# A change to a kernel

A Trainium2 kernel in Tile. Each change is traced through the code before it is run; then its result is given, and at the end why.

## The inputs

From the reference program:

~~~python
D_MODEL = 1024
BATCH = 1
SEQ = 256
DEPTH = 2
GRID_W = 64
CTX_LEN = 256
NA_HEADS = 8
HEAD_DIM = 64
NA_WIDTH = NA_HEADS * HEAD_DIM
WIN_H_MAX = 8
WIN_W = 16
QBLK_W = 16
KBLK_W = QBLK_W + WIN_W
ROPE_THETA = 100.0
HY_WIDTH = 512
HY_ORDER = 2
HY_SHORT = 3
HY_BANDS = 16
HY_EMB = 1 + 2 * HY_BANDS
HY_FILTER_HIDDEN = 64
HY_SIN_FREQ = 1.0
HY_MAX_DECAY = math.log(1e-2) / 0.3
HY_MIN_DECAY = math.log(1e-2) / 1.5
N_BRANCH = 2
IN_COLS = 3 * NA_WIDTH + (HY_ORDER + 1) * HY_WIDTH + N_BRANCH * D_MODEL
N_GROUPS = 4
EXPERTS_PER_GROUP = 8
N_EXPERTS = N_GROUPS * EXPERTS_PER_GROUP
TOP_K = 2
D_EXPERT = 256
EPS = 1e-6
F32 = jnp.float32
kernel_name = 'hybrid_natten_hyena_hmoe_block'
_drawn_inputs = setup_inputs
def setup_inputs(seed: int = 0) -> dict:
    key = jax.random.key(seed)
    ks = list(jax.random.split(key, 40))
    cnt = [0]
    def nrm(shape, scale):
        k = ks[cnt[0]]
        cnt[0] += 1
        return scale * jax.random.normal(k, shape, F32)
    D = D_MODEL
    G, E, F = N_GROUPS, EXPERTS_PER_GROUP, D_EXPERT
    return {
        'x': nrm((BATCH, SEQ, D), 1.0),
        'c': nrm((BATCH, D), 1.0),
        'ctx': nrm((BATCH, CTX_LEN, D), 1.0),
        'c_ctx': nrm((D,), 1.0),
        'ada_w': nrm((DEPTH, D, 6 * D), 0.5 * D ** -0.5),
        'ada_b': nrm((DEPTH, 6 * D), 0.02),
        'norm_mix': 1.0 + nrm((DEPTH, D), 0.05),
        'norm_ffn': 1.0 + nrm((DEPTH, D), 0.05),
        'w_in': nrm((DEPTH, D, IN_COLS), D ** -0.5),
        'q_norm': 1.0 + nrm((DEPTH, HEAD_DIM), 0.05),
        'k_norm': 1.0 + nrm((DEPTH, HEAD_DIM), 0.05),
        'rpb': nrm((DEPTH, NA_HEADS, 2 * WIN_H_MAX - 1, 2 * WIN_W - 1), 0.1),
        'short_w': nrm((DEPTH, HY_SHORT, (HY_ORDER + 1) * HY_WIDTH), 0.5),
        'short_b': nrm((DEPTH, (HY_ORDER + 1) * HY_WIDTH), 0.02),
        'flt_w1': nrm((DEPTH, HY_EMB, HY_FILTER_HIDDEN), HY_EMB ** -0.5),
        'flt_b1': nrm((DEPTH, HY_FILTER_HIDDEN), 0.1),
        'flt_w2': nrm((DEPTH, HY_FILTER_HIDDEN, HY_FILTER_HIDDEN), HY_FILTER_HIDDEN ** -0.5),
        'flt_b2': nrm((DEPTH, HY_FILTER_HIDDEN), 0.1),
        'flt_w3': nrm((DEPTH, HY_FILTER_HIDDEN, 2 * HY_ORDER * HY_WIDTH), HY_FILTER_HIDDEN ** -0.5),
        'hy_skip': nrm((DEPTH, HY_ORDER, HY_WIDTH), 1.0),
        'w_br_a': nrm((DEPTH, NA_WIDTH, D), NA_WIDTH ** -0.5),
        'w_br_b': nrm((DEPTH, HY_WIDTH, D), HY_WIDTH ** -0.5),
        'w_out': nrm((DEPTH, D, D), D ** -0.5),
        'w_group': nrm((DEPTH, D, G), D ** -0.5),
        'b_group': nrm((DEPTH, G), 0.01),
        'w_router': nrm((DEPTH, D, G * E), D ** -0.5),
        'b_router': nrm((DEPTH, G * E), 0.01),
        'moe_w1': nrm((DEPTH, G, E, D, F), D ** -0.5),
        'moe_w3': nrm((DEPTH, G, E, D, F), D ** -0.5),
        'moe_w2': nrm((DEPTH, G, E, F, D), F ** -0.5),
    }
def setup_inputs(seed=0):
    import zlib
    import numpy as np
    out = dict(_drawn_inputs(seed))
    spreads = {}
    factors = {'q_norm': 8.0,
     'k_norm': 8.0,
     'rpb': 23.03,
     'short_b': 6.476,
     'flt_b1': 5.444,
     'flt_b2': 4.581,
     'b_group': 7.448,
     'b_router': 5.667}
    for name, (base, spread) in spreads.items():
        noise = np.random.default_rng([zlib.crc32(name.encode()), seed]).standard_normal(out[name].shape)
        drawn = base * np.exp(spread * noise) if base else spread * noise
        out[name] = jnp.asarray(drawn.astype(out[name].dtype))
    for name, factor in factors.items():
        out[name] = (out[name] * factor).astype(out[name].dtype)
    return out
~~~

## The kernel

This version passes the check below. Parts that the changes do not touch are left out, as marked.

~~~python
import math
from contextlib import ExitStack
import numpy as np
import concourse.bass as bass
import concourse.tile as tile
from concourse import mybir
from concourse.bass import ds
F32 = mybir.dt.float32
F32R = mybir.dt.float32r
BF16 = mybir.dt.bfloat16
I32 = mybir.dt.int32
AF = mybir.ActivationFunctionType
ALU = mybir.AluOpType
AX = mybir.AxisListType
P = 128
D = 1024
KC = 8
NH = 8
NEG = -1.0e30
EPS = 1e-6
CAP = 64
# ... lines 22 to 44 left out
def _constants():
    cst = np.zeros((P, 720), np.float32)
# ... lines 47 to 66 left out
    tt = (t.astype(np.float32) / np.float32(255)).astype(np.float32)
# ... lines 68 to 78 left out
    dcy = np.stack([dec, decb], 0).reshape(2, P, 2, 512).transpose(1, 0, 2, 3).reshape(P, 2048).copy()
# ... lines 80 to 82 left out
    return dict(cst=cst, fmain=fmain, gtab=gtab, zt=zt, dcy=dcy, iotr=iotr)
def _pack(inp):
# ... lines 85 to 87 left out
    cc = np.zeros((P, KC, 32), np.float32)
# ... lines 89 to 110 left out
    sw = np.concatenate([f["short_w"], f["short_b"][:, None, :]], 1)
# ... lines 112 to 120 left out
    flt = np.zeros((2, 2, 64, 258 + 1024), np.float32)
# ... lines 122 to 127 left out
    flt = flt.reshape(2, P, 258 + 1024)
# ... lines 129 to 134 left out
    ws = np.clip(qc - 8, 0, 48)
# ... lines 136 to 141 left out
class Prog:
    def __init__(self, ctx, tc, a, out, dbg=None, stop=None):
        self.tc, self.nc, self.a, self.out, self.dbg, self.stop = tc, tc.nc, a, out, dbg or {}, stop
        nc = self.nc
        self.sp = ctx.enter_context(tc.tile_pool(name="slots", bufs=1))
        self.tp = ctx.enter_context(tc.tile_pool(name="tmp", bufs=1))
        self.cp = ctx.enter_context(tc.tile_pool(name="cst", bufs=1))
        self.pp = ctx.enter_context(tc.tile_pool(name="ps", bufs=1, space=bass.MemoryType.PSUM))
        self.dp = ctx.enter_context(tc.tile_pool(name="dr", bufs=1, space=bass.MemoryType.DRAM))
# ... lines 151 to 156 left out
    def S(self, k, shape, dt=F32, name="s"):
        return self.sp.tile(shape, dt, tag=f"s{k}", name=self.nm(name))
    def T4(self, shape, dt=F32, name="t4"):
        return self.tp.tile(shape, dt, tag="t4", bufs=2, name=self.nm(name))
    def T2(self, shape, dt=F32, name="t2"):
        return self.tp.tile(shape, dt, tag="t2", bufs=4, name=self.nm(name))
    def TH(self, shape, dt=F32, name="th"):
        return self.tp.tile(shape, dt, tag="th", bufs=2, name=self.nm(name))
    def M2(self, shape, dt=F32, name="m2"):
        return self.tp.tile(shape, dt, tag="m2", bufs=2, name=self.nm(name))
    def st(self, shape, tag, bufs=2, dt=F32):
        return self.cp.tile(shape, dt, tag=tag, bufs=bufs, name=self.nm(tag))
    def ps(self, tag, shape=None, dt=F32):
        banks = self.banks[tag]
        k = banks[self.pi.get(tag, 0) % len(banks)]
        self.pi[tag] = self.pi.get(tag, 0) + 1
        return self.pp.tile(shape or [P, 512], dt, tag=f"p{k}", name=self.nm("p" + tag))
    def load(self, k, ap, shape, name="w", dt=F32):
        t = self.S(k, [P, 2048], dt, name)
        self.nc.sync.dma_start(t, ap)
        if len(shape) == 3:
            return t.rearrange("p (a b) -> p a b", a=shape[1])
        if len(shape) == 4:
            return t.rearrange("p (a b c) -> p a b c", a=shape[1], b=shape[2])
        return t
    def tt(self, out, a, b, op, eng=None):
        (eng or self.nc.vector).tensor_tensor(out=out, in0=a, in1=b, op=op)
    def act(self, out, in_, func=AF.Copy, **kw):
        self.nc.scalar.activation(out, in_, func, **kw)
    def split(self, hi, lo, src, eng=None, act_hi=True):
# ... lines 187 to 199 left out
    def rsq(self, out, in_, n, shape):
        nc = self.nc
        t = self.st(shape, "rsq", 2)
        nc.vector.tensor_scalar(out=t, in0=in_, scalar1=1.0 / n, scalar2=EPS, op0=ALU.mult, op1=ALU.add)
# ... lines 204 to 208 left out
    def build(self):
        nc, a = self.nc, self.a
        self.filter_hidden()
        cst = self.cp.tile([P, 592], F32, name="cst")
        nc.sync.dma_start(cst, a["cst"][:, 0:592])
        up = self.M2([P, P], name="up")
        nc.sync.dma_start(up, a["cst"][:, 592:720])
        self.ident = cst[:, 0:128]
        self.ones = cst[:, 128:256]
        self.iota = cst[:, 256:320]
        self.cos = cst[:, 320:448].rearrange("p (q d) -> p q d", q=2)
        self.sin = cst[:, 448:576].rearrange("p (q d) -> p q d", q=2)
        self.cst = cst
        self.sums = [self.dp.tile([2 * n * P, D], F32, name=f"ybuf{n}") for n in (4, 2)]
        self.rows = [self.dp.tile([n * P, D], F32, name=f"h2d{n}") for n in (4, 2)]
        self.mh = self.cp.tile([P, 32], F32, name="mh")
        nc.vector.memset(self.mh, -0.5)
        self.ub = self.cp.tile([P, 256], BF16, name="ub")
        nc.vector.tensor_copy(self.ub[:, 0:P], cst[:, 128:256])
        nc.vector.tensor_copy(self.ub[:, P : 2 * P], up)
        self.idr = self.cp.tile([P, P], F32R, name="idr")
        nc.vector.tensor_copy(self.idr, cst[:, 0:128])
        self.cc = self.cp.tile([P, KC, 32], F32, tag="cc", name="cc")
        nc.sync.dma_start(self.cc, a["cc"].rearrange("p (k m) -> p k m", k=KC))
        self.act(self.cc, self.cc, AF.Silu)
        self.e0 = self.cp.tile([P, 32], F32, name="e0")
        nc.vector.memset(self.e0, 0.0)
        nc.vector.memset(self.e0[:, 0:1], 1.0)
        self.modd = self.dp.tile([2, 4, 2, D], F32, name="modd")
        self.CM = [self.cp.tile([P, 2, 2, KC], F32, name=f"CM{l}") for l in range(2)]
        self.AB = [self.cp.tile([P, 2, 2, KC], F32, name=f"AB{l}") for l in range(2)]
        self.nmix = self.cp.tile([P, 2, KC], F32, name="nmix")
        nc.sync.dma_start(self.nmix, a["nmix"])
        self.pend_ada = []
        for l in range(2):
            for g in range(3):
                for kc in range(KC if 3 * l + g < 4 else 0):
                    self.pend_ada.append((l, g, kc))
# ... lines 247 to 253 stand in the diff
            if self.stop and self.stop.endswith(str(l)):
                return
    def ada_step(self, slot):
        nc = self.nc
# ... lines 258 to 260 left out
        w = self.load(slot, self.a["ada"][3 * l + g, kc], [P, 2048], "ada")
        if kc == 0:
            self.ada_ps = self.ps("D")
            self.ada_md = self.M2([P, 512], name="md")
            nc.sync.dma_start(self.ada_md, self.a["adab"][l, g])
        for j in range(4):
            nc.tensor.matmul(
                self.ada_ps[32 * j : 32 * j + 32, :], self.cc[:, kc, :], w[:, 512 * j : 512 * j + 512],
# ... lines 269 to 272 left out
    def ada_sums(self, n, slots, ka):
# ... lines 274 to 280 left out
        for half in range(2):
            w = self.load(slots[half], self.a["adaj"][g - 1, j, half], [P, 4, 512], "ada")
            for k4 in range(4):
                c = self.cc[:, 4 * half + k4, 0:1]
# ... lines 285 to 289 left out
            self.ada_ps = self.ps("D")
# ... lines 291 to 294 left out
    def ada_finish(self, l, g):
# ... lines 296 to 299 left out
            pt = self.ps("D", [P, 4, P])
# ... lines 301 to 308 left out
        else:
# ... lines 310 to 314 left out
            pt = self.ps("D", [P, 4, P])
# ... lines 316 to 319 left out
                nc.vector.tensor_copy(self.CM[l][:, 2 - g, s, :].rearrange("p (j b) -> p j b", j=2),
                                      v[:, 2:4, :, s] if g == 1 else v[:, 0:2, :, s])
            for j in range(4):
# ... lines 323 to 329 stand in the diff
            self.split(wsp[:, 0], wsp[:, 1], ws[n // 2][:, :, n % 2 * P : n % 2 * P + P])
            parts.append(wsp)
        return ws, parts
    def bcast(self, l, pidx, k, ns):
        t = self.T4([P, 1, D], name="bc") if k is None else self.S(k, [P, 2, D], name="bc")
        for s in range(ns):
            self.nc.sync.dma_start(t[:, s, :], self.modd[l, pidx, s : s + 1, :].partition_broadcast(P)[:, 0, :])
        return t
    def layer(self, l):
        nc, a = self.nc, self.a
        full = l == 0
        nt = 4 if full else 2
        ns = nt // 2
        nw = nt * P
        prm = self.st([P, 176], "prm", 1)
# ... lines 345 to 351 stand in the diff
            return wslots[(wi[0] - 1) % len(wslots)]
        aring, ai = [6, 7, 8, 9, 12, 4, 5], [0]
        def aslot():
            ai[0] += 1
            return aring[(ai[0] - 1) % len(aring)]
        def wsslot():
            wsi[0] += 1
            return wss[(wsi[0] - 1) % len(wss)]
# ... lines 360 to 369 left out
        def head(tiles):
            i0, n = tiles[0], len(tiles)
            for i in tiles:
# ... lines 373 to 375 left out
                x_ = xs[i // 2][:, i % 2, :]
                if full:
                    rs = self.st([P, 1], "rs", 4)
                    ss = self.st([P, 2], "ss", 4)
                    j = self.T4([P, D], name="sqj")
                    self.act(j, x_, AF.Square, accum_out=ss[:, 0:1])
# ... lines 382 to 384 left out
                nc.vector.tensor_scalar(out=xn[i // 2][:, i % 2, :], in0=x_, scalar1=rs, scalar2=None, op0=ALU.mult)
            for kc in range(KC):
# ... lines 387 to 392 left out
                for s in range(i0 // 2, i0 // 2 + n // 2):
                    b = 2 * s - i0
                    self.act(hf[:, b : b + 2, :], pt[:, b : b + 2, :], AF.Identity,
                             scale=self.AB[l][:, 0, s, kc : kc + 1], bias=self.AB[l][:, 1, s, kc : kc + 1])
                h_, l_ = hpart(kc, i0 * P, (i0 + n) * P)
                self.split(h_, l_, hf.rearrange("p i t -> p (i t)"), act_hi=False)
        if full:
            head([0, 1, 2, 3])
# ... lines 401 to 410 stand in the diff
            else:
                wsp = self.S(wsslot(), [P, 2, KC, P], F32R, name="wsp")
                (self.wsplit if full or wsi[0] > 6 else self.split)(wsp[:, 0], wsp[:, 1], w[:, :, mt * P : mt * P + P])
# ... lines 414 to 419 left out
            x1 = self.S(12, [P, 4, 512], name="x1")
            x2 = self.S(13, [P, 4, 512], name="x2")
        else:
# ... lines 423 to 433 stand in the diff
            for i in range(nt):
                nc.tensor.transpose(tr[:, i, :], uq[:, i // 2, i % 2, :], self.ident)
            cs = slice((m % 4) * P, (m % 4) * P + P)
# ... lines 437 to 442 left out
        for c in range(6):
            if not full and c < 2:
                w = self.early[0][c]
            else:
                w = self.load(wslot(), a["win"][l, 6 + c], [P, KC, 256], "win")
            for mt in range(2):
# ... lines 449 to 452 left out
                u = self.TH([P, nw], name="u") if m < 8 else x2[:, m - 8, :]
                self.act(u, pt, AF.Identity, scale=sw[:, m, 1:2], bias=sw[:, m, 3:4])
                pv_, uv = pt.rearrange("p (s t) -> p s t", s=ns), u.rearrange("p (s t) -> p s t", s=ns)
                nc.vector.scalar_tensor_tensor(out=uv[:, :, 1:256], in0=pv_[:, :, 0:255], scalar=sw[:, m, 0:1],
                                               in1=uv[:, :, 1:256], op0=ALU.mult, op1=ALU.add)
                nc.vector.scalar_tensor_tensor(out=uv[:, :, 0:255], in0=pv_[:, :, 1:256], scalar=sw[:, m, 2:3],
                                               in1=uv[:, :, 0:255], op0=ALU.mult, op1=ALU.add)
                if m < 8:
# ... lines 461 to 470 stand in the diff
            wss[:] = [7, 8]
            wslots[:] = [4, 5]
            aring[:] = [6, 9]
# ... lines 474 to 477 left out
        def qkv():
            for c in (4, 5, 2, 3, 0, 1):
                w = self.load(wslot(), a["win"][l, c], [P, KC, 256], "win")
                ntq = nt if c < 2 else 4
                pts = [self.ps("A", [P, 256]) for i in range(ntq)]
                for half in range(2):
# ... lines 484 to 493 left out
                    yield
                for _ in range(2 if full else 0):
# ... lines 496 to 498 left out
        if full:
            ft = self.ft
        else:
            ft = self.load_ft(20)
        gshape = [P, 2, 2, 2, P]
        gt = self.S(19, gshape, F32R, name="gt") if full else self.T4(gshape, F32R, name="gt")
# ... lines 505 to 509 left out
        def conv_freq(zin, H):
# ... lines 511 to 513 left out
            for j in range(2):
                Z = []
                for s4 in (j, 2 + j):
                    pz = self.ps("B")
                    for r in range(2):
                        self.mm3(pz, (ft[:, 0, r, s4, :], ft[:, 1, r, s4, :]), (zin[:, 0, r, :], zin[:, 1, r, :]),
                                 r == 0, r == 1)
                    Z.append(pz)
# ... lines 522 to 545 left out
                pz = self.ps("C")
# ... lines 547 to 559 left out
                pz = self.ps("B", [P, 2, P])
# ... lines 561 to 571 left out
        for _ in qkv_steps:
# ... lines 573 to 598 left out
            pt = self.ps("D", [P, 4, P])
# ... lines 600 to 602 left out
        for which, raw in ((1, kraw), (0, qraw)):
            for i in range(nt if which == 0 else 4):
# ... lines 605 to 613 left out
                if i < 2:
                    c1 = self.T2([P, NH, 64], name="c1")
                    c2 = self.T2([P, NH, 64], name="c2")
# ... lines 617 to 676 left out
            pt = self.ps("D", [P, 4, P])
# ... lines 678 to 683 left out
                pv = self.ps("C", [P, 256])
# ... lines 685 to 687 left out
                    sc = [self.ps("B") for _ in range(2)]
# ... lines 689 to 732 left out
        for br in (1, 0):
            for half in range(2):
                w = self.load(wslot(), a["wbr"][l, br, half], [P, 4, 512], "wbr")
                for g2 in range(2):
                    wsp = self.S(wsslot(), [P, 2, 4, 256], F32R, name="wsp")
                    self.wsplit(wsp[:, 0], wsp[:, 1], w[:, :, g2 * 256 : g2 * 256 + 256])
                    for mm in range(2):
# ... lines 740 to 753 left out
                        if br == 0:
                            self.tt(g_, g_, sg(8 + m), ALU.add)
                            yh, yl = yy(m)
                            self.act(yh, g_, scale=0.5)
                            nc.vector.scalar_tensor_tensor(out=yl, in0=g_, scalar=0.5, in1=yh.bitcast(F32),
                                                           op0=ALU.mult, op1=ALU.subtract)
        V = nc.vector
# ... lines 761 to 772 left out
        for s in range(ns):
            self.tt(wrs[:, s], wr, self.CM[l][:, 1, s, :].unsqueeze(2).to_broadcast([P, KC, 36]), ALU.mult)
            pb = self.ps("C", [P, 36])
# ... lines 776 to 778 left out
            self.tt(wrs[:, s], wr, self.CM[l][:, 0, s, :].unsqueeze(2).to_broadcast([P, KC, 36]), ALU.mult)
        g1b = self.bcast(l, 0, 16 if full else None, ns)
        if full:
            xm = self.load_x(14, 15)
# ... lines 783 to 795 stand in the diff
                for kk in range(2):
                    yh, yl = yy(2 * k + kk)
                    self.mm3(pts[i], (yh[:, i * P : i * P + P], yl[:, i * P : i * P + P]),
                             (wsp[:, 0, kk, :], wsp[:, 1, kk, :]), 2 * k + kk == 0, 2 * k + kk == 7)
# ... lines 800 to 803 left out
            for kh in range(2):
                w = self.load(wslot(), a["wout"][l, half, kh], [P, 4, 512], "wout")
                for k2 in range(2):
                    wsp = self.S(wsslot(), [P, 2, 2, 512], F32R, name="wsp")
                    self.wsplit(wsp[:, 0], wsp[:, 1], w[:, 2 * k2 : 2 * k2 + 2, :])
                    wsps.append(wsp)
                    for i in range(0 if half else nt):
                        mms(i, 2 * kh + k2, wsp)
            for i in range(nt):
                for k in range(4 if half else 0):
                    mms(i, k, wsps[k])
                x_ = xm[i // 2][:, i % 2, hs]
                xg = self.T2([P, 512], name="xg")
                self.tt(xg, pts[i], g1b[:, i // 2, hs], ALU.mult)
                self.tt(x_, x_, xg, ALU.add)
                pt = self.ps("B", [P, 4, P])
                for k4 in range(4):
                    nc.tensor.transpose(pt[:, k4, :], x_[:, k4 * P : k4 * P + P], self.ident)
                xt = self.T2([P, 4, P], name="xmT")
                self.act(xt, pt)
                pl = self.ps("C", [P, 36])
# ... lines 825 to 828 left out
                else:
                    V.tensor_copy(lg[:, i, :], pl)
                self.act(xg, x_, AF.Square, accum_out=ssq[i][:, half : half + 1])
        for i in range(nt):
            self.tap("xm", xm[i // 2][:, i % 2, :], (l, i))
        if self.stop == f"merge{l}":
            return
        self.moe(l, nt, ns, xm, ssq, rtr, lg, bb)
    def load_x(self, *slots):
        xs = []
        for j, k in enumerate(slots):
# ... lines 840 to 842 left out
            xs.append(t)
        return xs
    def load_ft(self, k):
        ft = self.S(k, [P, 2, 2, 4, P], F32R, name="ft")
        self.nc.gpsimd.dma_start(ft, self.a["fmain"].rearrange("p (x r k q) -> p x r k q", x=2, r=2, k=4))
        return ft
    def sin_reduced(self, dst, src):
        nc = self.nc
        t = self.T2([P, 256], name="sr")
        c1, c2 = 6.28125, 2.0 * math.pi - 6.28125
# ... lines 853 to 855 left out
        nc.vector.scalar_tensor_tensor(out=src, in0=t, scalar=-c2, in1=src, op0=ALU.mult, op1=ALU.add)
        nc.vector.tensor_scalar(out=src, in0=src, scalar1=math.pi, scalar2=-math.pi, op0=ALU.min, op1=ALU.max)
        self.act(dst, src, AF.Sin)
# ... lines 859 to 866 stand in the diff
        for l in range(2):
            sc = fl[:, 896 * l : 896 * l + 896]
            nc.sync.dma_start(sc[:, 0:258], a["flt"][l, :, 0:258])
            hid = []
            for n in range(2):
                ph = self.ps("B", [P, 256])
                lhs = sc[0:33, 0:128] if n == 0 else sc[0:64, 128:256]
                nc.tensor.matmul(ph, lhs, zt[0:33, :] if n == 0 else hid[0][0:64, :], start=True, stop=True)
                ar = self.TH([P, 256], name="ar")
                nc.vector.tensor_scalar(out=ar, in0=ph, scalar1=sc[:, 256 + n : 257 + n], scalar2=None, op0=ALU.add)
# ... lines 877 to 897 stand in the diff
        for r in range(2):
            hfb = []
            for d in range(2):
                ph = self.ps(pB)
                hf = slice(64 * d, 64 * d + 64)
                nc.tensor.matmul(ph, hid[hf, r * P : r * P + P], w3[hf, o * 512 : o * 512 + 512], start=True, stop=True)
                hx = self.T2([P, 512], name="hx")
                self.tt(hx, ph, dcy[:, d, r, :], ALU.mult)
                hfb.append(hx)
            for q, op in ((0, ALU.add), (1, ALU.subtract)):
# ... lines 908 to 910 left out
            ab = self.TH([P, 512], name="ab")
# ... lines 912 to 915 left out
            abs_.append(ab)
            nc.tensor.matmul(pn, self.ones, ab, start=r == 0, stop=r == 1)
        sk = skb[:, o * 512 : o * 512 + 512]
        nc.vector.scalar_tensor_tensor(out=sk, in0=pn, scalar=EPS, in1=sk, op0=ALU.add, op1=ALU.mult)
        pcn = self.ps(pC, [P, 4])
        for cm in range(4):
# ... lines 922 to 930 stand in the diff
                pz = self.ps(pA)
                for r in range(2):
                    self.mm3(pz, (ft[:, 0, r, 2 * q + j, :], ft[:, 1, r, 2 * q + j, :]),
# ... lines 934 to 939 left out
    def moe(self, l, nt, ns, xm, ssq, rtr, lg, bb):
        nc, a = self.nc, self.a
        full = l == 0
        sy0, sy1 = (17, 18) if full else (10, 13)
        if full:
            sc2b = self.bcast(l, 2, sy0, ns)
            sh2b = self.bcast(l, 1, sy1, ns)
        else:
            b2 = self.S(sy0, [P, 2, D], name="bc")
            for s in range(2):
                nc.sync.dma_start(b2[:, s, :], self.modd[l, 2 - s, 0:1, :].partition_broadcast(P)[:, 0, :])
            sc2b, sh2b = b2[:, 0:1, :], b2[:, 1:2, :]
        rss = []
        for i in range(nt):
            self.tt(ssq[i][:, 0:1], ssq[i][:, 0:1], ssq[i][:, 1:2], ALU.add)
            rs = self.st([P, 1], "rs", 4)
            self.rsq(rs, ssq[i][:, 0:1], D, [P, 1])
            rss.append(rs)
            nc.vector.scalar_tensor_tensor(out=lg[:, i, :], in0=lg[:, i, :], scalar=rs, in1=bb[:, i // 2, :],
                                           op0=ALU.mult, op1=ALU.add)
        V = nc.vector
# ... lines 961 to 970 left out
        def first_max(src, w, tag):
            mx = st3(1, "m" + tag)
            V.tensor_reduce(out=mx, in_=src, axis=AX.X, op=ALU.max)
            oh = st3(w, "o" + tag)
            self.tt(oh, src, mx.to_broadcast([P, nt, w]), ALU.is_equal)
            rv = st3(w, "r" + tag)
            self.tt(rv, oh, self.rev[:, 0:w].unsqueeze(1).to_broadcast([P, nt, w]), ALU.mult)
            m2 = st3(1, "n" + tag)
            V.tensor_reduce(out=m2, in_=rv, axis=AX.X, op=ALU.max)
            self.tt(oh, rv, m2.to_broadcast([P, nt, w]), ALU.is_equal)
            return oh, mx
        rev = scr[:, 1168:1200] if full else scr[:, 712:744]
        V.tensor_scalar(out=rev, in0=iot[:, 0:32], scalar1=-1.0, scalar2=64.0, op0=ALU.mult, op1=ALU.add)
# ... lines 984 to 986 left out
        V.tensor_scalar(out=pen, in0=goh, scalar1=-NEG, scalar2=NEG, op0=ALU.mult, op1=ALU.add)
        em = st3(32, "em")
        self.tt(em.rearrange("p i (g e) -> p i g e", g=4), el.rearrange("p i (g e) -> p i g e", g=4),
                pen.unsqueeze(3).to_broadcast([P, nt, 4, 8]), ALU.add)
        o1, m1 = first_max(em, 32, "a")
        V.scalar_tensor_tensor(out=em, in0=o1, scalar=2.0 * NEG, in1=em, op0=ALU.mult, op1=ALU.add)
        o2, m2 = first_max(em, 32, "b")
        sel = st3(32, "sel")
        selb = self.cp.tile([P, 4, 32], BF16, tag="selb", bufs=1, name=self.nm("selb"))
        self.tt(selb[:, 0:nt, :], o1, o2, ALU.add)
        self.tt(sel, o1, o2, ALU.add)
# ... lines 998 to 1007 stand in the diff
            for j in range(i + 1):
                nc.tensor.matmul(pq[:, i, :], up_b if j == i else ones_b, selb[:, j, :], start=j == 0, stop=j == i)
# ... lines 1010 to 1026 stand in the diff
        xts = (1, 17) if full else (1, 0)
        def onehot(q):
            pq = self.T2([P, nt, 4, CAP], BF16, name="pq")
# ... lines 1030 to 1057 stand in the diff
            z["xg"] = xg = self.S(xgs[q % 2], [P, 2, D], name="xg")
            if q < 2:
                nc.gpsimd.memset(xg, 0.0)
            for j in range(2):
# ... lines 1062 to 1069 stand in the diff
        self.act(ge, ge, AF.Exp)
        gp = st3(1, "gp")
        V.tensor_reduce(out=gp, in_=ge, axis=AX.X, op=ALU.add)
        V.reciprocal(gp, gp)
        ex = st3(1, "ex")
        self.tt(ex, m2, m1, ALU.subtract)
        self.act(ex, ex, AF.Exp)
        dn = st3(1, "dn")
        V.tensor_scalar(out=dn, in0=ex, scalar1=1.0, scalar2=None, op0=ALU.add)
        V.reciprocal(dn, dn)
        w1_ = st3(1, "w1")
        self.tt(w1_, gp, dn, ALU.mult)
        w2_ = st3(1, "w2")
        self.tt(w2_, w1_, ex, ALU.mult)
        cw = st3(32, "cw")
        c2 = st3(32, "c2")
# ... lines 1086 to 1097 stand in the diff
        cwd = self.dp.tile([P, nt, NEXP], F32, name=self.nm("cwd"))
        nc.sync.dma_start(posd, pos[:, 0:nt, :])
        nc.sync.dma_start(cwd, cw)
        pc = self.ps("C", [P, 32])
        for i in range(nt):
            nc.tensor.matmul(pc, ones_b, selb[:, i, :], start=i == 0, stop=i == nt - 1)
        mxc = self.st([P, 1], "mxc", 1)
        V.tensor_reduce(out=mxc, in_=pc, axis=AX.X, op=ALU.max)
        mi = self.cp.tile([P, 1], I32, tag="mi", bufs=1, name=self.nm("mi"))
        V.tensor_scalar(out=mxc, in0=mxc, scalar1=-1.0, scalar2=None, op0=ALU.add)
        V.tensor_copy(mi, mxc)
# ... lines 1109 to 1117 stand in the diff
            for j in range(2):
                for kp in range(2):
                    px = self.ps("G", [P, 4, P])
                    for k4 in range(4):
# ... lines 1122 to 1125 left out
        def spread(q):
            z = quads[q]
            z["PT"] = []
            for j in range(2):
                d = self.st([P, 2 * nt], "dt", 2)
                V.tensor_scalar(out=d, in0=self.cst[:, 576 : 576 + 2 * nt], scalar1=-1.0, scalar2=z["w4"][:, 0, j : j + 1],
                                op0=ALU.mult, op1=ALU.add)
                t = self.T2([P, 4, P], F32R, name="PT")
                self.tt(t.rearrange("p i (b s) -> p (i b) s", b=2)[:, 0 : 2 * nt, :], d.unsqueeze(2).to_broadcast([P, 2 * nt, CAP]),
                        iot.unsqueeze(1).to_broadcast([P, 2 * nt, CAP]), ALU.is_equal)
                z["PT"].append(t)
        def scatter(Y, gi, j):
            nc.gpsimd.indirect_dma_start(out=ybuf[:, :], out_offset=bass.IndirectOffsetOnAxis(ap=gi[:, 1, j : j + 1], axis=0),
                                         in_=Y, in_offset=None, bounds_check=2 * nt * P - 1, oob_is_err=False)
        def collect():
# ... lines 1141 to 1144 left out
            for i in range(nt):
                yt = [self.T4([P, D], name="yt") for _ in range(2)] if i % 2 or not full else [yr[:, 0, :], yr[:, 1, :]]
                for k in range(2):
                    nc.gpsimd.dma_start(yt[k], ybuf[(k * nt + i) * P : (k * nt + i) * P + P, :])
                ya, x_ = yt[0], xm[i // 2][:, i % 2, :]
                self.tt(ya, ya, yt[1], ALU.add, nc.gpsimd)
                self.tt(ya, ya, g2[:, i // 2, :], ALU.mult)
                self.tt(x_, x_, ya, ALU.add)
        ssn = [self.st([P, 2], "ss", 4) for _ in range(nt if full else 0)]
        rsn = [self.st([P, 1], "rs", 4) for _ in range(nt if full else 0)]
        def residual(i, half, y, q=8):
            hs = slice(half * 512, half * 512 + 512)
            x_, g_ = xm[i // 2][:, i % 2, hs], g2[:, i // 2, hs]
            if not full:
                ya = self.M2([P, 512], name="xg")
                self.tt(ya, y, g_, ALU.mult)
                self.tt(x_, x_, ya, ALU.add)
                return
            if i > 1 and (q == 7 or y is None):
                if not rest:
                    rest.append(self.S(21, [P, 2, D], name="rest"))
                ya = rest[0][:, i % 2, hs]
            else:
                ya = (self.T4 if half else self.M2)([P, 512], name="xg")
            if y is not None:
                self.tt(ya, y, g_, ALU.mult)
            if q != 7 or i < 2:
                self.tt(x_, x_, ya, ALU.add)
            if q > 6 and (i < 2 or y is None):
                self.act(ya, x_, AF.Square, accum_out=ssn[i][:, half : half + 1])
                if half:
# ... lines 1176 to 1187 stand in the diff
            for i in range(nt):
                for hs in (slice(0, 512), slice(512, D)):
                    nc.sync.dma_start(self.out[0, i * P : i * P + P, hs], xm[0][:, i, hs])
        self.xres, self.rsn = xm, rsn
        self.residual = residual
    def hidden(self, pa, cws):
        nc = self.nc
        sl = self.TH([P, 256], name="sl")
        self.act(sl, pa[:, 0:256], AF.Silu)
        hd = self.TH([P, 256], name="hd")
        nc.vector.scalar_tensor_tensor(out=hd, in0=sl, scalar=cws, in1=pa[:, 256:512], op0=ALU.mult, op1=ALU.mult)
        ptt = self.ps("X", [P, 2, P])
# ... lines 1200 to 1204 left out
    def first_round(self, l, nt, quads, parts, ys):
        nc, a = self.nc, self.a
        prepare, pull, turn, spread, scatter, collect, residual = parts
        full = l == 0
# ... lines 1209 to 1215 stand in the diff
            ring = [15, 18, 11, 13, 16, 21, 2, 3, 17, 19, 4, 5, 6, 7, 8, 9]
        nr = len(ring)
        def fetch():
            while ri[0] < 96 and (ri[0] < nr or order[ri[0] - nr] in done):
                (e, k), s = order[ri[0]], ring[ri[0] % nr]
                ri[0] += 1
                if full or ri[0] < 95:
                    wt[(e, k)] = self.load(s, a["wexp"][l, e, k], [P, 4, 512] if k < 2 else [P, 2, D], "we")
                    continue
                wt[(e, k)] = self.S(s, [P, 2, D], name="we")
                for half in range(2 if ri[0] == 96 else 0):
                    for x in (e - 1, e):
                        hs = slice(half * 512, half * 512 + 512)
                        nc.sync.dma_start(wt[(x, k)][:, :, hs], a["wexp"][l, x, k].rearrange("p (f n) -> p f n", f=2)[:, :, hs])
        def w13(p, xT, fill):
            pa = self.ps("W")
            j = p % 2
            for kc in range(KC):
                for e in range(2):
                    cs = slice((2 * j + e) * CAP, (2 * j + e) * CAP + CAP)
                    nc.tensor.matmul(pa[64 * e : 64 * e + 64, :], xT[:, kc, cs], wt[(2 * p + e, kc // 4)][:, kc % 4, :],
                                     start=kc == 0, stop=kc == KC - 1)
                if kc % 4 == 3:
                    done.update([(2 * p, kc // 4), (2 * p + 1, kc // 4)])
# ... lines 1240 to 1243 left out
        def w2(p, hdT, out):
            def unit(half):
                py = self.ps("W")
                hs = slice(half * 512, half * 512 + 512)
                for fc in range(2):
                    for e in range(2):
                        nc.tensor.matmul(py[64 * e : 64 * e + 64, :], hdT[:, fc, 64 * e : 64 * e + 64],
                                         wt[(2 * p + e, 2)][:, fc, hs], start=fc == 0, stop=fc == 1)
                out(half, hs, py)
                if half:
                    done.update([(2 * p, 2), (2 * p + 1, 2)])
                    fetch()
            return [lambda: unit(0), lambda: unit(1)]
        def to_rows(gi, j):
            Y = self.T4([P, D], name="Y")
            def out(half, hs, py):
                self.act(Y[:, hs], py)
                if half:
                    scatter(Y, gi, j)
            return out
        def to_parts(Y):
            return lambda half, hs, py: self.split(Y[:, 0, hs], Y[:, 1, hs], py)
        def combine(q):
            Ys, PT = quads[q]["Y"], quads[q]["PT"]
# ... lines 1268 to 1270 left out
            def unit(m, i, half):
                pc = self.ps("G" if q == 6 or m % 4 > 1 else "Q")
                hs = slice(half * 512, half * 512 + 512)
# ... lines 1274 to 1316 left out
    def overflow(self, l, nt, iv, posd, cwd, hd2, add, slots):
        nc, a, V = self.nc, self.a, self.nc.vector
# ... lines 1319 to 1329 left out
        pp_ = self.ps("D", [CAP, 4, P], F32R)
        ip = self.ps("C", [CAP, 2])
# ... lines 1332 to 1340 left out
        V.tensor_scalar(out=cs[:, 2:3], in0=cs[:, 0:1], scalar1=0.0, scalar2=float(1 << 20), op0=ALU.is_equal, op1=ALU.mult)
        V.scalar_tensor_tensor(out=cs[:, 2:3], in0=cs[:, 0:1], scalar=-1.0, in1=cs[:, 2:3], op0=ALU.add, op1=ALU.add)
        gi = self.st([CAP, 1], "ogi", 1, I32)
# ... lines 1344 to 1354 left out
        pa = self.ps("B", [CAP, 512])
# ... lines 1356 to 1363 left out
        V.scalar_tensor_tensor(out=hd, in0=sl, scalar=cs[:, 1:2], in1=pa[:, 256:512], op0=ALU.mult, op1=ALU.mult)
        ptt = self.ps("D", [P, 2, CAP])
# ... lines 1366 to 1369 left out
        for half in range(2):
            py = self.ps("B", [CAP, 512])
# ... lines 1372 to 1380 left out
                pc = self.ps("C")
# ... lines 1382 to 1401 left out
~~~

## The check

Each version is built for the chip and then run in the instruction-level simulator with its race detector on. The run must end, and the outputs must be finite and agree with the reference within bounds. A version can fail by a data race, a semaphore race, a deadlock, NaN or inf, wrong values, a read of memory that it has not written, or a refusal by the build. The simulator fills memory that was never written with NaN and refuses most reads of bytes that still belong to an earlier tile. Tile gives a tile its slot at its first write; tiles of one tag take their slots in the order in which the code first writes them, while other ready work may be reordered; a deadlock over slots is found when the kernel is built. The race detector takes semaphore waits and drains, with what follows from them, as order. Queue order serves between TensorE's matmuls and transposes, except in the row-tile case below; on another engine it does not order a compute instruction's write after an earlier compute instruction's read, whatever the distance. It also counts as data races, when nothing orders them, two engines on one PSUM bank and 32-partition quadrant, reads included; two matmuls from different row tiles of one tiling mode into one bank and quadrant; and two Pool instructions in which different Q7 cores both read or both write the same 16 partitions, the cores being counted from each operand's start partition. A wait on an engine's compute instruction covers its earlier compute instructions. Most reads of SBUF or PSUM bytes last written under another tensor's name are refused, padding included.

## Change 1, to the kernel above

~~~diff
--- before.py
+++ after.py
@@ -247,7 +247,7 @@
         self.ada_ps = None
         for s in (4, 5):
             self.ada_step(s)
-        self.fin = self.filter_load(0, 14, 16, 15, self.T4([P, D], name="skb"))
+        self.fin = self.filter_load(14, 16, 15)
         self.xres = self.load_x(20, 21)
         for l in range(2):
             self.layer(l)
@@ -323,7 +323,7 @@
                 pidx = 2 * (g - 1) + j // 2
                 nc.sync.dma_start(self.modd[l, pidx, :, (j % 2) * 512 : (j % 2) * 512 + 512], md[32 * j : 32 * j + 2, :])
     def early_win(self):
-        ws = [self.load(4 + c, self.a["win"][1, 6 + c], [P, KC, 256], "win") for c in range(2)]
+        ws = [self.load((16, 18)[c], self.a["win"][1, 6 + c], [P, KC, 256], "win") for c in range(2)]
         parts = []
         for n in range(2):
             wsp = self.S((12, 11)[n], [P, 2, KC, P], F32R, name="wsp")
@@ -345,7 +345,7 @@
         nc.sync.dma_start(prm, a["prm"][l])
         wslots = [4, 5, 6]
         early = [] if full else list(self.early[1])
-        wi, wsi = [0 if full else 2], [0]
+        wi, wsi = [0], [0]
         wss = [7, 8, 9]
         def wslot():
             wi[0] += 1
@@ -401,10 +401,8 @@
         else:
             head([0, 1])
         if full:
-            for _ in self.filter(0, 0, self.hid0, self.fin, (17, 19), 12, "B", "B", "C"):
-                pass
+            self.filter(0, 0, (17, 19), 12, "B", "B", "C")
             self.ft = self.fin[2]
-            nc.sync.dma_start(self.hidd[1], self.hid1)
         def proj_T(w, mt):
             if early:
                 wsp = early.pop(0)
@@ -423,11 +421,11 @@
             x12 = self.S(12, [P, 2, 1024], name="x12")
             x1 = x12[:, 0].rearrange("p (i c) -> p i c", i=2)
             x2 = x12[:, 1].rearrange("p (m t) -> p m t", m=4)
-        aring[:] = [21, 14, 16, 18, 17, 19, 20]
+        aring[:] = [21]
         sw = prm[:, 128:176].rearrange("p (m k) -> p m k", m=12)
         for o in range(1 if full else 2):
             self.tt(sw[:, 4 + 4 * o : 8 + 4 * o, :], sw[:, 4 + 4 * o : 8 + 4 * o, :],
-                    self.rn[:, o, :].unsqueeze(2).to_broadcast([P, 4, 4]), ALU.mult)
+                    self.rn[l][:, o, :].unsqueeze(2).to_broadcast([P, 4, 4]), ALU.mult)
         def by_parity(m, u):
             tr = self.ps("A", [P, nt, P])
             uq = u.rearrange("p (s q r) -> p s r q", s=ns, r=2)
@@ -461,10 +459,12 @@
                     late.append((m, u))
             for _ in range(2 if full else 0):
                 self.ada_step(aslot())
-            if c == 0 and full:
-                for _ in self.filter(0, 1, self.hid0, self.fin, (17, 19), 20, "B", "B", "C"):
-                    pass
-                self.tt(sw[:, 8:12, :], sw[:, 8:12, :], self.rn[:, 1, :].unsqueeze(2).to_broadcast([P, 4, 4]), ALU.mult)
+            if c < 3 and full:
+                self.filter(*((0, 1), (1, 0), (1, 1))[c], (17, 19), 20, "B", "B", "C")
+                if c == 0:
+                    self.tt(sw[:, 8:12, :], sw[:, 8:12, :], self.rn[0][:, 1, :].unsqueeze(2).to_broadcast([P, 4, 4]), ALU.mult)
+                if c == 2:
+                    aring[:] = [14, 16, 18, 17, 19, 20, 21]
             if c == 2 and not full:
                 head([2, 3])
         if full:
@@ -783,13 +783,6 @@
         else:
             xm = self.xres
         ssq = [self.st([P, 2], "ss", 4) for i in range(nt)]
-        if full:
-            hid = self.st([P, 256], "cc", 1)
-            nc.sync.dma_start(hid, self.hidd[1])
-            fin = self.filter_load(1, 12, 11, 19, self.T4([P, D], name="skb"))
-            for _ in self.filter(1, 0, hid, fin, (20, 13), 10, "B", "B", "D"):
-                pass
-            self.filt = lambda: self.filter(1, 1, hid, fin, (20, 13), 10, "B", "B", "D")
         for half in range(2):
             hs = slice(half * 512, half * 512 + 512)
             def mms(i, k, wsp):
@@ -859,8 +852,8 @@
     def filter_hidden(self):
         nc, a = self.nc, self.a
         self.Hd = self.dp.tile([2, 2, P, 2048], F32, name="Hd")
-        self.hidd = self.dp.tile([2, P, 256], F32, name="hidd")
-        self.rn = self.cp.tile([P, 2, 4], F32, name="rn")
+        self.rn = [self.cp.tile([P, 2, 4], F32, name=f"rn{l}") for l in range(2)]
+        self.hid = []
         fl = self.S(18, [P, 2048], name="fl")
         zt = fl[0:64, 1792:2048]
         nc.sync.dma_start(zt, a["zt"])
@@ -877,21 +870,23 @@
                 hd = sc[:, 384 + 256 * n : 640 + 256 * n]
                 self.sin_reduced(hd, ar)
                 hid.append(hd)
-            if l == 0:
-                self.hid0 = hid[1]
-            else:
-                self.hid1 = hid[1]
-    def filter_load(self, l, sw3, sdc, sft, skb):
+            self.hid.append(hid[1])
+    def filter_load(self, sw3, sdc, sft):
         nc, a = self.nc, self.a
-        w3 = self.S(sw3, [P, 1024], name="w3")
-        nc.sync.dma_start(w3, a["flt"][l, :, 258:1282])
+        w3 = self.S(sw3, [P, 2, 1024], name="w3")
+        skb = [self.T4([P, D], name="skb") for l in range(2)]
+        nc.sync.dma_start(w3[:, 0, :], a["flt"][0, :, 258:1282])
         dcy = self.load(sdc, a["dcy"], [P, 2, 2, 512], "dcy")
         ft = self.load_ft(sft)
-        nc.sync.dma_start(skb, a["skip"][l].partition_broadcast(P)[:, 0, :])
+        for l in range(2):
+            if l:
+                nc.sync.dma_start(w3[:, 1, :], a["flt"][1, :, 258:1282])
+            nc.sync.dma_start(skb[l], a["skip"][l].partition_broadcast(P)[:, 0, :])
         return w3, dcy, ft, skb
-    def filter(self, l, o, hid, fin, sdd, kH, pA, pB, pC):
+    def filter(self, l, o, sdd, kH, pA, pB, pC):
         nc = self.nc
-        w3, dcy, ft, skb = fin
+        w3, dcy, ft, skb = self.fin
+        w3, skb, hid, rn = w3[:, l, :], skb[l], self.hid[l], self.rn[l]
         sd = [self.S(k, [P, 2, 2, 512], F32R, name="sd") for k in sdd]
         pn = self.ps(pC)
         abs_ = []
@@ -922,9 +917,8 @@
             for r in range(2):
                 nc.tensor.matmul(pcn[:, cm : cm + 1], abs_[r][:, cm * P : cm * P + P], self.ones[:, 0:1],
                                  start=r == 0, stop=r == 1)
-        nc.vector.tensor_scalar(out=self.rn[:, o, :], in0=pcn, scalar1=EPS, scalar2=None, op0=ALU.add)
-        nc.vector.reciprocal(self.rn[:, o, :], self.rn[:, o, :])
-        yield
+        nc.vector.tensor_scalar(out=rn[:, o, :], in0=pcn, scalar1=EPS, scalar2=None, op0=ALU.add)
+        nc.vector.reciprocal(rn[:, o, :], rn[:, o, :])
         H = self.S(kH, [P, 2, 2, 512], name="H")
         for q in (1, 0):
             for j in range(2):
@@ -998,10 +992,10 @@
         ones_b, up_b = self.ub[:, 0:128], self.ub[:, 128:256]
         self.wv = rtr[:, 1200:1584] if full else rtr[:, 1072:1264]
         self.wv = self.wv.bitcast(BF16)
-        vc = self.wv[:, 0 : nt * 96].rearrange("p (i e v) -> p i e v", i=nt, v=3)
+        wv = self.wv.rearrange("p (i e v) -> p i e v", i=nt, v=6)
         for i in range(nt):
-            V.tensor_copy(vc[:, i, :, 0], self.cst[:, 584:585].to_broadcast([P, 32]))
-            V.tensor_copy(vc[:, i, :, 1], self.cst[:, 576 + 2 * i : 577 + 2 * i].to_broadcast([P, 32]))
+            V.tensor_copy(wv[:, i, :, 0], self.cst[:, 584:585].to_broadcast([P, 32]))
+            V.tensor_copy(wv[:, i, :, 1], self.cst[:, 576 + 2 * i : 577 + 2 * i].to_broadcast([P, 32]))
         pos = self.st([P, 4, 32], "prm", 1)
         pq = self.ps("C", [P, nt, 32])
         for i in range(nt):
@@ -1010,17 +1004,16 @@
         V.scalar_tensor_tensor(out=pos[:, 0:nt, :], in0=pq, scalar=1.0, in1=sel, op0=ALU.add, op1=ALU.mult)
         hd2 = self.rows[l]
         for i in range(nt):
-            for half in range(2):
-                hs = slice(half * 512, half * 512 + 512)
-                h2 = self.TH([P, 512], name="h2")
-                nc.vector.scalar_tensor_tensor(out=h2, in0=xm[i // 2][:, i % 2, hs], scalar=rss[i],
-                                               in1=sc2b[:, i // 2, hs], op0=ALU.mult, op1=ALU.mult)
-                eng = nc.gpsimd if i >= nt - 2 else None
-                self.tt(h2, h2, sh2b[:, i // 2, hs], ALU.add, eng)
-                nc.scalar.dma_start(hd2[i * P : i * P + P, hs], h2)
-        wv = self.wv.rearrange("p (x i e v) -> p x i e v", x=2, i=nt, v=3)
-        vi, vw = wv[:, 0], wv[:, 1]
-        V.tensor_scalar(out=vi[:, :, :, 2], in0=o2, scalar1=float(nt * P), scalar2=None, op0=ALU.mult)
+            x_, sc_ = xm[i // 2][:, i % 2, :], sc2b[:, i // 2, :]
+            h2 = sc_ if full and i == 1 else self.T4([P, D], name="h2")
+            if i < nt - 1:
+                V.scalar_tensor_tensor(out=h2, in0=x_, scalar=rss[i], in1=sc_, op0=ALU.mult, op1=ALU.mult)
+            else:
+                self.act(h2, x_, scale=rss[i])
+                self.tt(h2, h2, sc_, ALU.mult, nc.gpsimd)
+            self.tt(h2, h2, sh2b[:, i // 2, :], ALU.add, nc.gpsimd)
+            nc.scalar.dma_start(hd2[i * P : i * P + P, :], h2)
+        V.tensor_scalar(out=wv[:, :, :, 2], in0=o2, scalar1=float(nt * P), scalar2=None, op0=ALU.mult)
         ybuf = self.sums[l]
         BIG = float(1 << 20)
         xgs = (2, 3) if full else (12, 10)
@@ -1030,28 +1023,25 @@
             self.tt(pq, pos[:, 0:nt, 4 * q : 4 * q + 4].unsqueeze(3).to_broadcast([P, nt, 4, CAP]),
                     iot.unsqueeze(1).unsqueeze(1).to_broadcast([P, nt, 4, CAP]), ALU.is_equal)
             return pq.rearrange("p i e s -> p i (e s)")
-        def learn(q, pqf, v):
-            ip = self.ps("C", [P, 2, 3])
+        def learn(q, pqf, v0, v1):
+            ip = self.ps("C", [P, 2, v1 - v0])
             for j in range(2):
                 for e in range(2):
                     x = 2 * j + e
                     for i in range(nt):
                         nc.tensor.matmul(ip[64 * e : 64 * e + 64, j, :], pqf[:, i, CAP * x : CAP * x + CAP],
-                                         v[:, i, 4 * q + x, :], start=i == 0, stop=i == nt - 1)
+                                         wv[:, i, 4 * q + x, v0:v1], start=i == 0, stop=i == nt - 1)
             return ip
-        def index(q):
-            pqf = onehot(q)
-            ip = learn(q, pqf, vi)
+        def index(z, ip):
             w4 = self.st([P, 3, 2], "w4", 4)
             V.tensor_reduce(out=w4[:, 0], in_=ip[:, :, 0:2], axis=AX.X, op=ALU.add)
-            V.tensor_reduce(out=w4[:, 1], in_=ip, axis=AX.X, op=ALU.add)
+            V.tensor_reduce(out=w4[:, 1], in_=ip[:, :, 0:3], axis=AX.X, op=ALU.add)
             V.tensor_scalar(out=w4[:, 2], in0=w4[:, 0], scalar1=0.0, scalar2=BIG, op0=ALU.is_equal, op1=ALU.mult)
             gi = self.st([P, 2, 2], "gi", 8, I32)
             V.scalar_tensor_tensor(out=gi, in0=w4[:, 0:2], scalar=-1.0, in1=w4[:, 2].unsqueeze(1).to_broadcast([P, 2, 2]),
                                    op0=ALU.add, op1=ALU.add)
-            return dict(w4=w4, gi=gi, pqf=pqf)
-        def weights(q, z):
-            ip = learn(q, z["pqf"], vw)
+            z.update(w4=w4, gi=gi)
+        def weights(z, ip):
             z["cw"] = self.st([P, 2], "cws", 6)
             V.tensor_reduce(out=z["cw"], in_=ip, axis=AX.X, op=ALU.add)
         def pull(q, z):
@@ -1062,8 +1052,10 @@
                 nc.gpsimd.indirect_dma_start(out=xg[:, j, :], out_offset=None, in_=hd2[:, :],
                                              in_offset=bass.IndirectOffsetOnAxis(ap=z["gi"][:, 0, j : j + 1], axis=0),
                                              bounds_check=nt * P - 1, oob_is_err=False)
-        quads = [index(0), index(1)]
+        quads, first = [{}, {}], []
         for q in range(2):
+            first.append(onehot(q))
+            index(quads[q], learn(q, first[q], 0, 3))
             pull(q, quads[q])
         ge = st3(4, "ge")
         self.tt(ge, gl, gmx.to_broadcast(B3), ALU.subtract)
@@ -1086,12 +1078,12 @@
         self.tt(cw, o1, w1_.to_broadcast([P, nt, 32]), ALU.mult)
         self.tt(c2, o2, w2_.to_broadcast([P, nt, 32]), ALU.mult)
         self.tt(cw, cw, c2, ALU.add)
-        V.tensor_copy(vw[:, :, :, 0], cw)
-        self.tt(c2, cw, vw[:, :, :, 0], ALU.subtract)
-        V.tensor_copy(vw[:, :, :, 1], c2)
-        self.tt(vw[:, :, :, 2], c2, vw[:, :, :, 1], ALU.subtract)
+        V.tensor_copy(wv[:, :, :, 3], cw)
+        self.tt(c2, cw, wv[:, :, :, 3], ALU.subtract)
+        V.tensor_copy(wv[:, :, :, 4], c2)
+        self.tt(wv[:, :, :, 5], c2, wv[:, :, :, 4], ALU.subtract)
         for q in range(2):
-            weights(q, quads[q])
+            weights(quads[q], learn(q, first[q], 3, 6))
         self.tap("pos", pos, l)
         self.tap("cw", cw, l)
         posd = self.dp.tile([P, nt, NEXP], F32, name=self.nm("posd"))
@@ -1109,9 +1101,10 @@
         V.tensor_scalar(out=mi, in0=mi, scalar1=6, scalar2=None, op0=ALU.arith_shift_right)
         g2 = self.bcast(l, 3, 0, ns) if full else None
         def prepare(q):
-            z = index(q)
-            weights(q, z)
-            quads.append(z)
+            quads.append({})
+            ip = learn(q, onehot(q), 0, 6)
+            index(quads[q], ip)
+            weights(quads[q], ip[:, :, 3:6])
         def turn(q):
             z = quads[q]
             xT = self.S(xts[q % 2], [P, KC, 256], name="xT")
@@ -1176,12 +1169,9 @@
                     self.tt(ssn[i][:, 0:1], ssn[i][:, 0:1], ssn[i][:, 1:2], ALU.add)
                     self.rsq(rsn[i], ssn[i][:, 0:1], D, [P, 1])
         rest = []
-        if full:
-            for _ in self.filt():
-                pass
+        rounds = nc.values_load(mi[0:1, 0:1], min_val=0, max_val=nt * P // CAP - 1)
         prepare(2)
         self.first_round(l, nt, quads, (prepare, pull, turn, spread, scatter, collect, residual), (xgs, xts))
-        rounds = nc.values_load(mi[0:1, 0:1], min_val=0, max_val=nt * P // CAP - 1)
         with self.tc.If(rounds > 0), self.tc.For_i(0, rounds * NEXP, 1) as iv:
             self.overflow(l, nt, iv, posd, cwd, hd2, residual, (17, 18, 20) if full else (7, 9, 15))
         if not full:
@@ -1209,7 +1199,7 @@
         wt, done, ri = {}, set(), [0]
         if full:
             order = [(e + d, k) for e in range(0, NEXP, 2) for k in range(3) for d in range(2)]
-            ring = [4, 5, 6, 7, 8, 9, 16, 18, 20, 13, 10, 12, 11, 19]
+            ring = [10, 11, 12, 13, 19, 20, 4, 5, 6, 7, 8, 9, 16, 18]
         else:
             order = [(e, k) for e in range(NEXP) for k in range(3)]
             order[84:] = [(e, k) for e in range(28, 32) for k in range(2)] + [(e, 2) for e in range(28, 32)]
~~~

### Trace

1. The diff, in order.
- build: `filter_load(14, 16, 15)` drops the passed-in T4 `skb`.
- early_win: loads move from s4/s5 to s16/s18.
- layer: `wi` starts at 0. The filter is a plain call and the `hidd[1]` store goes. `aring` is `[21]`, then seven slots after c == 2. `rn` becomes a list per layer. Filters (0,1), (1,0), (1,1) run after c = 0, 1, 2 in layer 0.
- merge: the layer 1 filter block and `self.filt` go.
- filter_hidden: `rn[l]` and `self.hid` list, with no DRAM copy.
- filter_load: w3 [P,2,1024] in s14 and two `skb` tiles of tag t4.
- filter: picks per-layer views and the yield goes.
- moe: `wv` layout i,e,v=6; h2 in T4 with more Pool work; learn/index/weights rearranged; `values_load` moved earlier; ring for layer 0 permuted.

2. Sizes and indices. w3 is 2*1024*4 = 8192 B, equal to the [P,2048] F32 tiles of `load`. `rn` adds one 32 B tile. `wv` in layer 0 is 384 F32 words = 768 BF16 = 4*32*6; in layer 1 it is 192 words = 384 = 2*32*6. Columns 0 to 2 hold indices and 3 to 5 hold weights. `ip` is [P,2,6] in prepare and [P,2,3] at first, and `ip[:, :, 3:6]` matches v0=3, v1=6. These close.

3. Hidden rows. `hid[1]` is a view of `fl` in s18: columns 640:896 for l = 0 and 1536:1792 for l = 1. Who may take s18 before filter(1,1)? `aring[:] = [21]` keeps ada loads off s18 in c = 0, 1, 2, and s18 joins the ring only at `if c == 2`, after the last filter call. In the c loop, then, the lifetime holds. The earlier ring [6, 7, 8, 9, 12, 4, 5] has no 18 either. s14 (w3), s15 (ft), s16 (dcy) are likewise absent from the ring until then.

4. The T4 pool. `return self.tp.tile(shape, dt, tag="t4", bufs=2, ...)` gives two slots. Before the change one slot held `skb` of layer 0. Now `skb = [self.T4([P, D], name="skb") for l in range(2)]` makes two tiles, and the loop `nc.sync.dma_start(skb[l], ...)` writes both, in build, before `self.layer(0)`. From there t4 is full: skb[0] in one slot, skb[1] in the other.

5. When are they released? skb[0] is accessed in filter(0,0) with `sk = skb[:, 0:512]` and in filter(0,1) with `sk = skb[:, 512:1024]`, both by `scalar_tensor_tensor(out=sk, in0=pn, scalar=EPS, in1=sk, ...)`. So its last access is no earlier than filter(0,1), called after trip c = 0. skb[1] lives until filter(1,1), after c = 2.

6. Who wants a t4 slot in between? Layer 0 runs `head([0, 1, 2, 3])` first. With full true, trip i = 0 does `j = self.T4([P, D], name="sqj")` and `self.act(j, x_, AF.Square, accum_out=ss[:, 0:1])`. The write of j is its first write, so it needs a slot. Both are held; the nearest release is that of skb[0]. Before the change the second slot was free, and the four sqj tiles rotated through it one at a time.

7. Question: can filter(0,1) be scheduled ahead of head, since ready work may be reordered? Its inputs w3, dcy, hid[0] come from build. The STT on sk reads `pn`, and `pn` is the matmul `nc.tensor.matmul(pn, self.ones, ab, ...)` of `ab = self.TH([P, 512], name="ab")`. Tag th has two slots, and its tiles are first written in code order. In trip c = 0, before the filter call, `u = self.TH([P, nw], name="u") if m < 8` is taken for m = 0 and 1, first written by `self.act(u, pt, AF.Identity, ...)`. So ab of filter(0,1) cannot be first written until these u are.

8. What does u need? pt is the projection, whose moving operand comes from the h parts that head writes with `self.split(h_, l_, hf...)`. hf is scaled from the head's transposes. The same trip writes `xn[i // 2][:, i % 2, :]` from x_ and `scalar1=rs`. The row statistic comes from ss, produced by the Square that writes sqj. The lines making rs from ss are left out, but ss is made there and rs used in the next printed operation, so the link is plain. The projection lines proper are also left out; the name `proj_T(w, mt)` and the win weights leave it no other source.

9. The circle: sqj (i = 0) waits for skb[0]'s slot; skb[0] waits for the STT of filter(0,1); that waits for pn and ab; ab waits in tag th behind u; u waits for head's output; head's output waits for the Square writing sqj. No node can start. A second chain points the same way: H of filter(0,1) goes to slot 20, and slot 20 is xs[0] from `self.xres = self.load_x(20, 21)`, read by that same Square. Whether sk is read after H stands in left-out lines, so this chain is support only.

10. Could skb[1] be released first instead? Its first filter is after c = 1 and its last after c = 2, with u tiles of m = 2 to 5 ahead in th. It is later still, so no escape there.

11. Remaining places. `wi` at 0 makes the first layer 1 wslot 4; a reader-ordered reuse, no fault. Layer 1's rn[1] is written at c = 1 and 2 of layer 0, before its readers. In moe, `h2 = sc_` for i = 1 overwrites sc2b[:, 0] after i = 0 read it; i = 2, 3 read sc2b[:, 1], so values hold. The Pool operands h2, sc_, sh2b are all in SBUF, legal for GpSimd, which by the Trainium skill's PSUM page may not touch PSUM. The layer 0 ring holds the same 14 slots in another order. `values_load` moves ahead of prepare but still reads mi after its last shift. Nothing here is met before the circle.

12. Weighing: the riskiest change is two long-lived skb tiles in a two-slot tag that head also needs. The cycle of step 9 lies on every schedule, because th order and data dependence both bind. It would be found when slots are assigned at build, ahead of any simulation. The forecast is a deadlock over slot t4.

Verdict before the run: it deadlocks (chance of passing: 4 in 100).

### Result

The version deadlocked.

~~~text
DeadlockException: Deadlock detected!
Tile sqj_42_236 (needed by I-237, InstActivation from kernel.py::185) is waiting for a slot of tag 't4' of pool 'tmp' (bufs=2); all of that tag's slots are held by skb_20_164, skb_21_165.
Tile ada_103_513 (needed by I-514, InstDMACopy from kernel.py::176) is waiting for a slot of tag 's21' of pool 'slots' (bufs=1); all of that tag's slots are held by x_25_177.
Tile wsp_137_665 (needed by I-666, InstActivation from kernel.py::185) is waiting for a slot of tag 's7' of pool 'slots' (bufs=1); all of that tag's slots are held by wsp_96_440.
Tile ab2_125_570 (needed by I-572, InstActivation from kernel.py::185) is waiting for a slot of tag 'm2' of pool 'tmp' (bufs=2); all of that tag's slots are held by ab2_117_548, md_105_516.
Tile pB_130_604 (needed by I-605, InstMatmult from kernel.py::197) is waiting for a slot of tag 'p4' of pool 'ps' (bufs=1); all of that tag's slots are held by pB_128_588.
Tile pB_131_612 (needed by I-613, InstMatmult from kernel.py::197) is waiting for a slot of tag 'p5' of pool 'ps' (bufs=1); all of that tag's slots are held by pB_129_596.
Tile wsp_169_813 (needed by I-814, InstActivation from kernel.py::185) is waiting for a slot of tag 's8' of pool 'slots' (bufs=1); all of that tag's slots are held by wsp_99_472.
Tile wsp_173_854 (needed by I-855, InstActivation from kernel.py::185) is waiting for a slot of tag 's9' of pool 'slots' (bufs=1); all of that tag's slots are held by wsp_133_624.
Tile win_216_1099 (needed by I-1100, InstDMACopy from kernel.py::176) is waiting for a slot of tag 's5' of pool 'slots' (bufs=1); all of that tag's slots are held by win_132_622.
Tile ada_222_1169 (needed by I-1170, InstDMACopy from kernel.py::176) is waiting for a slot of tag 's14' of pool 'slots' (bufs=1); all of that tag's slots are held by w3_19_163.
[cut]
~~~

## Trying a fix

Step 9 found it: sqj_42_236, the first head's tile, waits for tag t4 (bufs=2), held by skb_20_164 and skb_21_165. The rows need loading after head, for one filter at a time; another s slot's freedom rests on left-out lines.

~~~diff
--- before.py
+++ after.py
@@ -875,17 +875,15 @@
         nc, a = self.nc, self.a
         w3 = self.S(sw3, [P, 2, 1024], name="w3")
-        skb = [self.T4([P, D], name="skb") for l in range(2)]
         nc.sync.dma_start(w3[:, 0, :], a["flt"][0, :, 258:1282])
         dcy = self.load(sdc, a["dcy"], [P, 2, 2, 512], "dcy")
         ft = self.load_ft(sft)
-        for l in range(2):
-            if l:
-                nc.sync.dma_start(w3[:, 1, :], a["flt"][1, :, 258:1282])
-            nc.sync.dma_start(skb[l], a["skip"][l].partition_broadcast(P)[:, 0, :])
-        return w3, dcy, ft, skb
+        nc.sync.dma_start(w3[:, 1, :], a["flt"][1, :, 258:1282])
+        return w3, dcy, ft
     def filter(self, l, o, sdd, kH, pA, pB, pC):
         nc = self.nc
-        w3, dcy, ft, skb = self.fin
-        w3, skb, hid, rn = w3[:, l, :], skb[l], self.hid[l], self.rn[l]
+        w3, dcy, ft = self.fin
+        w3, hid, rn = w3[:, l, :], self.hid[l], self.rn[l]
+        skb = self.T4([P, D], name="skb")
+        nc.sync.dma_start(skb, self.a["skip"][l].partition_broadcast(P)[:, 0, :])
         sd = [self.S(k, [P, 2, 2, 512], F32R, name="sd") for k in sdd]
         pn = self.ps(pC)
~~~

All four sqj tiles now precede every skb in tag t4, and each skb lives through one filter only, so the circle is open and no memory is added. Each filter loads its whole row afresh and scales only its own half, so values hold. The main risk is a second circle, over th slots or PSUM banks, from the filters after c = 1 and 2, whose neighbouring lines are partly left out. The same pattern after c = 0 passed before. Chance of passing: 68 in 100.

The patched version passed the check.

The run confirms that t4 no longer deadlocks and that the feared second circle does not arise; the patched version was not run on a chip. The patch cures the fault. It gives up layer 0's load in build and makes four whole-row loads instead of two. "The rows need loading after head, for one filter at a time" is too strong: before the change layer 0's row was loaded in build. Deferring only layer 1's would likely mend it too.

## Why change 1 failed

The rule that decides the case comes from the check's text: a tile takes its slot at its first write, and tiles of one tag are first written in code order. A tag with `bufs=2` therefore has no slot for a third tile until one holder's last use has run. Before the change, build wrote layer 0's `skb` only, and layer 1's was taken in the merge part, so head always had the second slot to rotate through.

On a chip. The build stops while the instructions are being ordered, so no program exists and nothing reaches a chip.

The trace in hindsight. Steps 4 to 9 decided it and hold. Recounted: w3 8192 B, `wv` 768 and 384 BF16 values, the same 14 ring slots, two `u` tiles of tag th per trip for m below 8, besides the `ab` tiles of a filter call.

Step 8 rested on left-out lines for the link from ss to rs and from the h parts to the projection; step 9's second chain, through slot 20, is marked there as support only. The result settles that both skb tiles are held while sqj waits. It does not print the th link of step 7. Step 11's reuse and `values_load` findings and step 2's `wv` findings are not shown by the failing run; the patched version keeps those lines unchanged and passed, which agrees with them, though no run tested any of them alone.

To carry over. When a change first writes a long-lived tile of a rotating tag earlier, or keeps it longer, count the slots held until each tile's last use, and check that every tile of that tag needed before that use still has one.
